# A change to a kernel

A Trainium2 kernel in raw Bass. Each change is traced through the code before it is run; then its result is given, and at the end why.

## The inputs

From the reference program:

~~~python
D_MODEL = 1024
BATCH = 1
SEQ = 512
DEPTH = 2
GRID_W = 64
EPS = 1e-6
Q_BLOCK = 128
ROPE_THETA = 10000.0
NEG_INF = -1e30
N_GROUPS = 4
GROUP_WIDTH = D_MODEL // N_GROUPS
MIX_WIDTH = N_GROUPS * GROUP_WIDTH
D_FF = 256 * ((8 * D_MODEL // 3 + 255) // 256)
NA_HEAD_DIM = 64
NA_HEADS = GROUP_WIDTH // NA_HEAD_DIM
NA_KH = 8
NA_KW = 16
MLA_HEADS = 4
MLA_V = GROUP_WIDTH // MLA_HEADS
MLA_NOPE = 64
MLA_ROPE = 32
MLA_Q_RANK = D_MODEL // 4
MLA_KV_RANK = D_MODEL // 8
DIFF_HEADS = 4
DIFF_V = GROUP_WIDTH // DIFF_HEADS
DIFF_QK = DIFF_V // 2
GQA_HEADS = 4
GQA_KV_HEADS = 2
GQA_DIM = GROUP_WIDTH // GQA_HEADS
T5_BUCKETS = 32
T5_MAX_DIST = 128
A_IN = 3 * NA_HEADS * NA_HEAD_DIM
B_IN = MLA_Q_RANK + MLA_KV_RANK + MLA_ROPE
C_IN = 3 * DIFF_HEADS * DIFF_V
D_IN = (GQA_HEADS + 2 * GQA_KV_HEADS) * GQA_DIM
IN_WIDTH = A_IN + B_IN + C_IN + D_IN
IN_SPLITS = [A_IN, A_IN + B_IN, A_IN + B_IN + C_IN]
DEPTH_2 = 1
D_MIX = D_MODEL
D_GROUP = D_MIX // 4
HEAD_DIM = 64
def setup_inputs(seed=0):
    out = dict(first_inputs(seed))
    for name, value in second_inputs(seed + 1).items():
        if name != "x":
            out[name + "_2"] = value
    return out
def setup_inputs(seed=0):
    import zlib
    import numpy as np
    out = dict(_drawn_inputs(seed))
    spreads = {}
    factors = {'na_q_norm': 2.801,
     'na_k_norm': 3.006,
     'mla_q_lat_norm': 3.06,
     'mla_q_norm': 3.273,
     'mla_k_norm': 2.911,
     'diff_q_norm': 3.804,
     'diff_k_norm': 3.815,
     'gqa_q_norm': 3.039,
     'b_forget_2': 46.28,
     'rwkv_w2_2': 8.0,
     'rwkv_a0_2': 4.501,
     'rwkv_a2_2': 4.441,
     'rwkv_ln_g_2': 5.867,
     'rwkv_ln_b_2': 8.0,
     'lru_conv_b_2': 4.053,
     'lru_b_a_2': 64.0,
     'lru_b_x_2': 50.524}
    for name, (base, spread) in spreads.items():
        noise = np.random.default_rng([zlib.crc32(name.encode()), seed]).standard_normal(out[name].shape)
        drawn = base * np.exp(spread * noise) if base else spread * noise
        out[name] = jnp.asarray(drawn.astype(out[name].dtype))
    for name, factor in factors.items():
        out[name] = (out[name] * factor).astype(out[name].dtype)
    return out
~~~

## The kernel

This version passes the check below. Parts that the changes do not touch are left out, as marked.

~~~python
from contextlib import ExitStack
import numpy as np
import concourse.bass as bass
from concourse import mybir
F32 = mybir.dt.float32
F32R = mybir.dt.float32r
ALU = mybir.AluOpType
ACT = mybir.ActivationFunctionType
AX = mybir.AxisListType
P = 128
D = 1024
S = 512
DEPTH = 2
# ... lines 14 to 20 left out
T = S // P
HEADS = 4
# ... lines 23 to 81 left out
MIXERS = ["na", "diff", "gqa", "mla"]
MIX_AT = {"na": 0, "mla": 1, "diff": 2, "gqa": 3}
MIX_END = {m: max(u for u, x in enumerate(UNITS) if x[0] == m) for m in MIXERS}
# ... lines 85 to 99 left out
TURNS = ([("na", t, None) for t in range(T)] + [("lat", t, EVERY * t) for t in range(T)] +
         [("diff", t, EVERY * (T + t)) for t in range(T)] + [("gqa", t, GQ_TURN + EVERY * t) for t in range(T)] +
         [("up", m, UP + EVERY * m) for m in range(2 * T)] + [("mla", m, ML_TURN + EVERY * m) for m in range(2 * T)] +
         [("y " + m, j, MIX_END[m] + GN_TURN) for m in MIXERS for j in range(2)])
TURNS.sort(key=lambda x: -1 if x[2] is None else x[2])
# ... lines 105 to 111 left out
assert all(len({TURNS[n][0] for n in x}) == 1 for at, x in TURNS_BY_STEP.items() if at is not None)
def nth(step, first, every, n):
    k, rest = divmod(step - first, every)
    return k if rest == 0 and 0 <= k < n else None
# ... lines 116 to 156 left out
N_CHUNK = S // CHUNK
# ... lines 158 to 162 left out
                  ("ln_g", G), ("ln_b", G), ("lora_w", G), ("w_a", P), ("w_x", P)):
    SMALL[_name] = sum(n for _, n in SMALL.values()), _n
N_SMALL_CONST = SMALL["ln_g"][0]
# ... lines 166 to 172 stand in the diff
          "key_root": 14, "decay_logs": 14, "decay_exps": 15, "key": 15, "beta": 16, "features": 17}
assert BESIDE["features"] < N_FOX + 2
def at_layer(l, per_layer, n):
    return l * per_layer + n
def build_program(nc, A, out):
    ctx = ExitStack()
    with ctx:
        place = [(nc.sbuf_base + 63) // 64 * 64]
        def sb(name, shape, dtype=F32, at=None):
            size = 4 * int(np.prod(shape[1:]))
            if at is None:
# ... lines 184 to 186 left out
        def sem(name):
            return ctx.enter_context(nc.semaphore(name))
# ... lines 189 to 244 left out
        bank = [ctx.enter_context(nc.psum_tensor(f"bank{b}", [P, S], F32)) for b in range(8)]
        SCORE, TURNED, MIXED, MISC = 0, 2, 4, 6
# ... lines 247 to 253 left out
        OPERAND_2 = DEPTH * 3 * KD
# ... lines 255 to 284 left out
        y_split = sem("y_split")
# ... lines 286 to 348 left out
        rw_r, rw_k, rw_v, rw_lora = rw_mix[:, 0:2], rw_mix[:, 2:4], rw_mix[:, 4:6], rw_mix[:, 6, :]
        rw_ld, rw_cum, rw_a, rw_kk = (tiles(work, 14 + 2 * j, 2) for j in range(4))
        rw_inv, rw_prev, rw_dec = (tiles(work, 2 * j, 2) for j in range(3))
        rw_alpha, rw_beta, rw_kappa = (tiles(t5_flat, 2 * j, 2) for j in range(3))
        rw_norm = rw_kappa
        rw_rho, rw_bonus, rw_key = rw_r, rw_cum, rw_ld
        states = wide[:, FQ_T * S:FQ_T * S + 3 * P].rearrange("p (z n) -> p z n", z=3)
        tail = t5_flat[:, 6 * S:6 * S + 2 * N_CHUNK].rearrange("p (j g) -> p j g", j=2)
        bonus = t5_flat[:, 6 * S + 2 * N_CHUNK:6 * S + 2 * N_CHUNK + T * HEADS].rearrange("p (t h) -> p t h", t=T)
        v_tok, alpha_tok, beta_tok = (tokens(work, 2 * j) for j in range(3))
        kappa_tok, y_tok, y_sq = (tokens(work, 14 + 2 * j) for j in range(3))
# ... lines 360 to 383 left out
        fox_taken = sem("fox_taken")
# ... lines 385 to 387 left out
        turn2_copied = sem("turn2_copied")
# ... lines 389 to 412 left out
        kk_least = sem("kk_least")
        kk_root = sem("kk_root")
        decay_logs = sem("decay_logs")
# ... lines 416 to 421 stand in the diff
        level_u = [sem(f"level_u{par}") for par in range(2)]
        level_u_ready = [sem(f"level_u_ready{par}") for par in range(2)]
        level_done = [sem(f"level_done{par}") for par in range(2)]
# ... lines 425 to 460 left out
        def _(sp):
# ... lines 462 to 500 left out
            with sp.Fori(0, DEPTH) as l:
# ... lines 502 to 511 left out
            def load_columns2(n, w, pieces):
                load_columns(DEPTH, n, w, pieces)
            for n, pieces in enumerate(IN2_PANELS):
                if n == 2:
                    sp.wait_ge(x_ready, 4 * DEPTH + 1)
# ... lines 517 to 532 left out
        def _(pool):
# ... lines 534 to 543 left out
            with pool.Fori(0, DEPTH) as l:
# ... lines 545 to 556 left out
            add_squares(4 * DEPTH)
        @block.tensor
        def _(pe):
# ... lines 560 to 567 left out
            def root_sums(n, spread_too=True):
                pe.wait_ge(ones_ready, 1)
                pe.wait_ge(sq_added, (n + 1) * (KD - 1))
                for t in range(T):
                    last = pe.matmul(bank[MISC][:, t:t + 1], sq_sum[:, t * P:(t + 1) * P], ones[:, 0:1], start=True, stop=True)
                last.then_inc(ssq_ready, 1)
                pe.wait_ge(diag_ready, n + 1)
                if spread_too:
                    for t in range(T):
                        cut = slice(t * P, (t + 1) * P)
                        last = pe.matmul(bank[MISC + 1][:, cut], ones[:, :], diag[:, cut], start=True, stop=True)
                    last.then_inc(spread_done, 1)
                else:
                    pe.nop().then_inc(spread_done, 1)
            def product(to, left, right, n, ready=None, hid=None):
                for k in range(n):
                    if ready is not None:
                        pe.wait_ge(h_ready, ready + k + 1)
                    if hid is not None and k in (0, n - 1):
# ... lines 587 to 591 left out
            def h_parts(cut=slice(None)):
                return [lambda k, x=x: x[:, k, cut] for x in (h_hi, h_lo)]
            def w_parts(i, k, n, cut, a=0):
                return [lambda k_, x=x: x[:, k_, cut] for x in parts(i, k, n, a)]
            def split(l, i, more=0):
                pe.wait_ge(split_ready[i % 2], used(l, i, more) + 2)
            def gate_up(l, i, b, g, more=0, ready=None):
                split(l, i, more)
                pe.wait_ge(pair_free, g + 1)
                for j in range(2):
                    last = product(bank[2 * b + j][:, :], w_parts(i, KD, P, slice(None), j * D), h_parts(), KD,
                                   ready if j == 0 else None)
                last.then_inc(gate_up_done, 1)
            def down(l, i, b, d, hid_count, more=0):
                split(l, i, more)
                pe.wait_ge(down_added, d + 1)
                product(bank[MIXED + b][:, :], w_parts(i, KH, P, slice(None)),
# ... lines 609 to 627 left out
            def project(l):
                for n, (a, w) in enumerate(IN_CHUNKS):
# ... lines 630 to 634 left out
                    for t in range(T):
# ... lines 636 to 638 left out
                        product(bank[m % 4][:, 0:w], h_parts(slice(t * P, (t + 1) * P)), w_parts(i, KD, w, slice(None)), KD,
# ... lines 640 to 642 left out
            def turn(l, n):
                kind, t, _ = TURNS[n]
                if n >= 2:
                    freed, count = turns_freed(n - 2)
                    pe.wait_ge({"turn": turn_copied, "up": up_copied, "y": y_split}[freed],
                               at_layer(l, {"turn": N_TP, "up": 2 * T, "y": 2 * len(MIXERS)}[freed], count))
                b = bank[MISC + n % 2]
# ... lines 650 to 661 left out
                else:
                    mixer = MIXERS.index(kind[2:])
                    pe.wait_ge(gn_scaled, at_layer(l, len(MIXERS), mixer + 1))
# ... lines 665 to 679 left out
            def operands(mixer, h, i):
                cut = slice(i * P, (i + 1) * P)
# ... lines 682 to 689 left out
                return qk_T[b:b + n, q, cut], qk_T[b:b + n, k, :]
# ... lines 691 to 694 left out
            def attention(l):
                pe.wait_ge(proj_copied, at_layer(l, N_PROJ, N_PROJ))
                for step in range(N_U + GN_COPY):
# ... lines 698 to 719 left out
                    if step - 3 in OUTPUTS:
# ... lines 721 to 725 left out
                        for t in range(T):
                            last = pe.matmul(bank[MIXED + v % 2][:, 0:HD], probsT[:, v % 2, t * P:(t + 1) * P],
# ... lines 728 to 731 left out
            def project_out(l, first, split_all, done, added, count):
                pe.wait_ge(y_split, split_all)
                for c in range(D // PW):
                    split(l, first + c)
                    for j in range(PW // P):
# ... lines 737 to 739 left out
                        product(bank[d % 4][:, :], w_parts(first + c, KD, PW, slice(j * P, (j + 1) * P)), h_parts(), KD)\
                            .then_inc(done, 1)
            with pe.Fori(0, DEPTH) as l:
# ... lines 743 to 745 left out
                project_out(l, PAN_OUT, at_layer(l, 2 * len(MIXERS), 2 * len(MIXERS)), out_done, out_added,
# ... lines 747 to 749 left out
            def project2():
                for m, (n, kind, at, t) in enumerate(IN2_STEPS):
                    if t == 0:
                        split(DEPTH, n)
# ... lines 754 to 759 left out
                    if kind == "tok":
                        last = product(bank[m % 4][:, 0:G], h_parts(slice(t * P, (t + 1) * P)),
                                       w_parts(n, KD, G, slice(None)), KD, ready)
                    else:
                        last = product(bank[m % 4][:, :], w_parts(n, KD, P if kind == "lora" else G,
                                                                  slice(t * P, (t + 1) * P)), h_parts(), KD, ready)
                    last.then_inc(in2_done, 1)
                    if m == 3:
# ... lines 768 to 777 stand in the diff
            def lru_gate_products(ct):
                if ct:
                    pe.wait_ge(lru_acts, 1)
                else:
                    pe.wait_ge(lru_conv, 1)
                for g, name in enumerate(("w_a", "w_x")):
                    for par in range(2):
                        rows_ = slice(par * HD, (par + 1) * HD)
                        last = pe.matmul(bank[MISC + g][rows_, :], small(name)[rows_, ct * HD:(ct + 1) * HD],
                                         lru_xc[rows_, ct, :], start=True, stop=True)
                last.then_inc(lru_gates, 1)
            def rwkv_rates(ct):
# ... lines 790 to 794 left out
                cut = slice(ct * P, (ct + 1) * P)
                for g in range(2):
                    rows_ = slice(g * RW_LORA, (g + 1) * RW_LORA)
                    last = pe.matmul(bank[MISC + g][:, :], small("lora_w")[rows_, cut], rw_lora[rows_, :],
                                     start=True, stop=True)
                last.then_inc(lora_up, 1)
            def rwkv_key_sums():
                pe.wait_ge(kk_sq, 1)
                pe.wait_ge(rates_ready, 2)
                for ct in range(2):
                    last = pe.matmul(bank[MISC + ct][:, :], small("head_ones"), rw_norm[:, ct, :], start=True, stop=True)
# ... lines 806 to 814 left out
            def fox():
# ... lines 816 to 818 left out
                for step in range(N_FOX + 2):
                    u = step
                    if u < N_FOX:
# ... lines 822 to 825 left out
                        b, cut = h % 2 * HD, slice(i * P, (i + 1) * P)
                        s = bank[SCORE + u % 2][:, 0:n]
                        pe.matmul(s, feat2[b:b + HD, FQ_T + h // 2, cut], feat2[b:b + HD, FK_T + h // 2, 0:n],
                                  start=True, stop=False)
                        pe.wait_ge(cum_ready, h + 1)
                        pe.matmul(s, cum_sel[:, h, cut], ones_wide[0:HEADS, 0:n], start=False, stop=False)
# ... lines 832 to 834 left out
                    if 0 <= u < N_FOX:
# ... lines 836 to 843 left out
                    if 0 <= u < N_FOX:
                        h, i = FOX_UNITS[u]
                        pe.wait_ge(fox_T, u + 1)
                        if u >= 2:
                            pe.wait_ge(fox_taken, u - 1)
                        for t in range(i + 1):
                            last = pe.matmul(bank[MIXED + u % 2][:, 0:HD], probsT[:, u % 2, t * P:(t + 1) * P],
                                             tok2[:, t, TOK_V + h * HD:TOK_V + (h + 1) * HD], start=(t == 0), stop=(t == i))
# ... lines 852 to 858 stand in the diff
                        h, i = FOX_UNITS[u]
                        n = (i + 1) * P
                        if u >= 2:
# ... lines 862 to 866 left out
                    if 0 <= u < N_FOX:
# ... lines 868 to 874 left out
                    u = step - 3
                    if 0 <= u < N_FOX:
                        h, i = FOX_UNITS[u]
# ... lines 878 to 904 stand in the diff
                    cut = slice(c * P, (c + 1) * P)
                    if c:
                        pe.wait_ge(y_ready, c)
                    for par in range(2):
                        rows_ = slice(par * HD, (par + 1) * HD)
                        for b, right in ((par, rw_alpha), (2 + par, rw_rho)):
                            for j, left in enumerate((rw_beta, rw_kappa)):
                                for pair in range(2):
                                    o = (2 * j + pair) * P
# ... lines 914 to 919 stand in the diff
                            o = slice(q * P, (q + 1) * P)
                            last = pe.transpose(bank[LEVEL_U[par]][:, o], level_T[:, o], ident[:, :])
                        last.then_inc(level_u[par], 1)
# ... lines 923 to 927 left out
                    for v in range(1, LEVELS):
                        for par in range(2):
                            pe.wait_ge(inverse_ready[par], c * LEVELS + v)
                            for q in (2 * par, 2 * par + 1):
                                o = slice(q * P, (q + 1) * P)
                                last = pe.matmul(bank[LEVEL_U[par]][:, o], level_T[:, o], inverse[:, o], start=True, stop=True)
                            last.then_inc(level_u[par], 1)
                        for par in range(2):
                            pe.wait_ge(level_u_ready[par], c * (LEVELS - 1) + v)
                            for q in (2 * par, 2 * par + 1):
                                o = slice(q * P, (q + 1) * P)
# ... lines 939 to 955 left out
                    for half in range(2):
                        g = 2 * c + half
                        rows_ = slice(half * HD, (half + 1) * HD)
                        pe.wait_ge(wu_ready, c + 1)
                        pe.wait_ge(state_ready, g + 1)
                        for q in range(HEADS):
                            h, pair, par = head_of(q)
                            feat = slice(par * HD, (par + 1) * HD)
# ... lines 964 to 968 left out
                        for q in range(HEADS):
                            h, pair, par = head_of(q)
                            o = bank[0][par * HD:(par + 1) * HD, pair * HD:(pair + 1) * HD]
                            head = slice(h * HD, (h + 1) * HD)
# ... lines 973 to 975 left out
                    for q in range(HEADS):
                        h, pair, par = head_of(q)
                        head = slice(h * HD, (h + 1) * HD)
                        feat = slice(par * HD, (par + 1) * HD)
                        o = bank[2 + par][:, pair * HD:(pair + 1) * HD]
                        pe.matmul(o, pairs_r[:, par, (2 + pair) * P:(3 + pair) * P], v_tok[:, c, head], start=True, stop=False)
                        for half in range(2):
                            rows_ = slice(half * HD, (half + 1) * HD)
# ... lines 984 to 987 left out
                                      start=False, stop=False, skip_group_check=True)
                        last = pe.matmul(o, pairs_r[:, par, pair * P:(pair + 1) * P], sa_tok[:, q * HD:(q + 1) * HD],
                                         start=False, stop=True)
# ... lines 991 to 1004 stand in the diff
            pe.wait_ge(x_ready, 4 * DEPTH + 3)
            for t in range(T):
# ... lines 1007 to 1015 left out
        def _(act):
# ... lines 1017 to 1019 left out
            def norm_in(n, first=None, later=None):
                if first is None:
                    act.wait_ge(x_ready, n + 1)
                for k in range(KD):
                    if first is not None:
# ... lines 1025 to 1029 left out
                    if k == KD - 1 and later is not None:
# ... lines 1031 to 1051 left out
            def ffn(l, f):
                c = 0 if f == 1 else 2
                n_norm = at_layer(l, 4, c)
                for half in range(2):
# ... lines 1056 to 1058 left out
                    def tile(j, i, next_):
                        at = bass.ds(i * (2 * S) + j * S, S) if i is not None else slice(j * S, (j + 1) * S)
                        turn_ = 0 if i is None else i * 2
                        more = 0 if i is None else i
# ... lines 1063 to 1101 left out
            def out_splits(l, first, done, count, after):
                for c in range(D // PW + 2):
# ... lines 1104 to 1107 left out
                    elif after is not None and c == D // PW:
# ... lines 1109 to 1121 left out
            def turn_copy(l, n):
                kind, t, _ = TURNS[n]
                act.wait_ge(turned, at_layer(l, N_TURNED, n + 1))
                whole = bank[MISC + n % 2]
# ... lines 1126 to 1130 left out
                cut = slice(t * P, (t + 1) * P)
                if kind == "lat":
                    for j in range(2):
                        act.activation(lat_T[:, j, cut], b[:, j, :], ACT.Copy, scale=col("mla_q_lat_norm", j))
                    last = act.activation(lat_T[:, 2, cut], b[:, 2, :], ACT.Copy, scale=col("mla_kv_lat_norm"))
                elif kind == "gqa":
                    last = act.copy(qk_T[:, GQ_T:GQ_T + 3, cut], b[:, 0:3, :])
# ... lines 1138 to 1140 left out
                else:
                    o = NA_T if kind == "na" else DF_T
                    act.activation(qk_T[:, o:o + 2, cut], b[:, 0:2, :], ACT.Copy, scale=col(kind + "_q_norm"))
                    last = act.activation(qk_T[:, o + 2:o + 4, cut], b[:, 2:4, :], ACT.Copy, scale=col(kind + "_k_norm"))
                last.then_inc(turn_copied, 1)
            def attention(l):
                act.wait_ge(lam_dots, at_layer(l, 1, 1))
                act.activation(lam[:, 0:2], lam[:, 0:2], ACT.Exp).then_inc(lam_exps, 1)
                for step in range(N_U + GN_COPY + 1):
                    for n, mixer in enumerate(MIXERS):
                        if step == MIX_END[mixer] + GN_COPY:
                            for j in range(2):
                                m = turn_at("y " + mixer, j)
                                act.wait_ge(turned, at_layer(l, N_TURNED, m + 1))
                                act.activation(h_hi[:, 2 * MIX_AT[mixer] + j, :], bank[MISC + m % 2][:, :], ACT.Copy,
# ... lines 1156 to 1174 left out
                    if step == UP_END:
                        act.nop().then_inc(hi_ready[PAN_LAT % 2], 1)
# ... lines 1177 to 1179 left out
                    for n, mixer in enumerate(MIXERS):
                        if step == MIX_END[mixer] + GN_ROOT:
                            act.wait_ge(gn_mean, at_layer(l, len(MIXERS), n + 1))
# ... lines 1183 to 1185 left out
            with act.Fori(0, DEPTH) as l:
# ... lines 1187 to 1208 left out
            def project2():
                norm_root(4 * DEPTH)
                act.drain()
                for m, (n, kind, at, t) in enumerate(IN2_STEPS):
# ... lines 1213 to 1225 left out
                    if (m + 1 == N_IN2 or IN2_STEPS[m + 1][0] != n) and n + 2 < len(IN2_PANELS):
                        split(DEPTH, n + 2, in2_width(n + 2))
# ... lines 1228 to 1236 left out
            def lru_sigmoids(ct):
                act.wait_ge(lru_gates, ct + 1)
                act.activation(lru_r[:, ct, :], bank[MISC][:, :], ACT.Sigmoid, bias=col2("lru_b_a_2", ct))
                act.activation(lru_i[:, ct, :], bank[MISC + 1][:, :], ACT.Sigmoid, bias=col2("lru_b_x_2", ct))\
# ... lines 1241 to 1260 left out
            def rwkv_sigmoids(ct):
                act.wait_ge(lora_up, ct + 1)
                act.activation(rw_ld[:, ct, :], bank[MISC][:, :], ACT.Sigmoid, bias=col2("rwkv_w0_2", ct))
                act.activation(rw_a[:, ct, :], bank[MISC + 1][:, :], ACT.Sigmoid, bias=col2("rwkv_a0_2", ct))\
# ... lines 1265 to 1284 left out
            def fox():
                for step in range(N_FOX + 1):
                    u = step
                    if u < N_FOX:
# ... lines 1289 to 1302 left out
            def stick():
                for step in range(N_FOX + 2):
                    u = step
                    if u < N_FOX:
# ... lines 1307 to 1317 left out
                    if 0 <= u < N_FOX:
# ... lines 1319 to 1324 left out
                    if u >= 0:
                        n = (FOX_UNITS[u][1] + 1) * P
                        act.wait_ge(sb_turned, u + 1)
# ... lines 1328 to 1346 stand in the diff
                    for v in range(1, LEVELS):
                        for par in range(2):
                            o = slice(par * 2 * P, (par + 1) * 2 * P)
                            act.wait_ge(level_u[par], c * LEVELS + v + 1)
                            act.copy(level_U[:, o], bank[LEVEL_U[par]][:, o]).then_inc(level_u_ready[par], 1)
                    act.wait_ge(wu_done, c + 1)
                    act.copy(w_T, bank[4][:, 0:G])
                    act.copy(u_tok, bank[5][:, 0:G]).then_inc(wu_ready, 1)
                act.wait_ge(yn_mean, 1)
                inverse_root(gn_rs[:, :, :], gn_ms[:, :, :]).then_inc(yn_root, 1)
            norm_in(4 * DEPTH, OPERAND_2)
# ... lines 1358 to 1370 stand in the diff
        @block.vector
        def _(dve):
            dve.memset(ones[:, :], 1.0).then_inc(ones_ready, 1)
            dve.nop().then_inc(pair_free, 2)
            dve.nop().then_inc(down_added, 2)
            for s in range(2):
                dve.nop().then_inc(split_ready[s], 1)
# ... lines 1378 to 1382 left out
            dve.nop().then_inc(x_ready, 1)
# ... lines 1384 to 1396 left out
            def norm_in(first, gain=None, later=None):
                gained(first, 0, gain)
                for k in range(KD):
# ... lines 1400 to 1402 left out
                    if k == KD - 1 and later is not None:
# ... lines 1404 to 1411 left out
            def norm_root(n, spread_too=True):
                dve.wait_ge(ssq_ready, n + 1)
                dve.tensor_scalar(mean_sq[:, :], bank[MISC][:, 0:T], 1.0 / D, EPS, ALU.mult, ALU.add).then_inc(mean_ready, 1)
# ... lines 1415 to 1418 left out
                if spread_too:
                    dve.wait_ge(spread_done, n + 1)
                    dve.tensor_copy(rstd, bank[MISC + 1][:, :])
# ... lines 1422 to 1465 left out
            def ffn(l, f):
                c = 0 if f == 1 else 2
                n_norm = at_layer(l, 4, c)
                for half in range(2):
# ... lines 1470 to 1472 left out
                    def tile(j, i, next_):
                        at = bass.ds(i * (2 * S) + j * S, S) if i is not None else slice(j * S, (j + 1) * S)
                        turn_ = 0 if i is None else i * 2
                        more = 0 if i is None else i
# ... lines 1477 to 1484 left out
                    def add(c, i):
                        turn_ = KD - 2 if i is None else i * 2
                        dve.wait_ge(down_done, d + turn_ + c + 1)
                        x = x_flat[:, bass.ds(i * (2 * S) + c * S, S)] if i is not None else xT[:, KD - 2 + c, :]
                        dve.scalar_tensor_tensor(x, bank[MIXED + c][:, :], 0.5, x, ALU.mult, ALU.add).then_inc(down_added, 1)
# ... lines 1490 to 1500 left out
                dve.nop().then_inc(x_ready, 1)
# ... lines 1502 to 1602 left out
            def mla_scale(l, t, j):
# ... lines 1604 to 1613 left out
                dve.nop().then_inc(prepared, 1)
            def prepare(l, step):
                t = nth(step, GQ_SUM, EVERY, T)
                if t is not None:
# ... lines 1618 to 1620 left out
                t = nth(step, GQ_SCALE, EVERY, T)
                if t is not None:
                    seg_scale(l, "gqa", t)
                t = nth(step, ML_SUM, 2 * EVERY, T)
                if t is not None:
                    mla_squares(l, t)
                t = nth(step, ML_SUM + 1, 2 * EVERY, T)
                if t is not None:
                    mla_sums(t)
                m = nth(step, ML_SCALE, EVERY, 2 * T)
                if m is not None:
                    mla_scale(l, *divmod(m, 2))
                if step == UP_END + 1:
                    dve.wait_ge(hi_ready[PAN_LAT % 2], used(l, PAN_LAT) + 1)
                    dve.nop().then_inc(split_ready[PAN_LAT % 2], 1)
# ... lines 1636 to 1654 left out
            def attention(l):
                dve.wait_ge(bias_ready, at_layer(l, 1, 1))
                for step in range(N_U + GN_COPY + 1):
                    for n, mixer in enumerate(MIXERS):
                        if step == MIX_END[mixer] + GN_COPY:
                            for j in range(2):
                                dve.wait_ge(y_hi_ready, at_layer(l, 2 * len(MIXERS), 2 * n + j + 1))
                                k = 2 * MIX_AT[mixer] + j
                                dve.scalar_tensor_tensor(h_lo[:, k, :], bank[MISC + turn_at("y " + mixer, j) % 2][:, :],
                                                         mix_gain(mixer, j), h_hi[:, k, :].bitcast(F32),
                                                         ALU.mult, ALU.subtract).then_inc(y_split, 1)
# ... lines 1666 to 1686 left out
                    if step - 3 in OUTPUTS:
# ... lines 1688 to 1695 left out
                        dve.tensor_scalar(mixed[:, MIXERS.index(mixer) % 2, i, h * HD:(h + 1) * HD],
                                          bank[MIXED + v % 2][:, 0:HD], share[:, at:at + 1], None, ALU.mult)\
                            .then_inc(mix_taken, 1)
                    prepare(l, step)
                    for n, mixer in enumerate(MIXERS):
# ... lines 1701 to 1716 left out
                        if step == MIX_END[mixer] + GN_SCALE:
                            dve.wait_ge(gn_root, at_layer(l, len(MIXERS), n + 1))
# ... lines 1719 to 1725 left out
            def project_out(l, first, done, added, count, after):
                for c in range(2):
                    split(l, first + c, PAN)
                for c in range(D // PW):
# ... lines 1730 to 1735 left out
                    elif after is not None and c + 2 == D // PW:
                        split(l, after, PAN)
                dve.drain()
                dve.nop().then_inc(x_ready, 1)
# ... lines 1740 to 1743 left out
            with dve.Fori(0, DEPTH) as l:
# ... lines 1745 to 1761 left out
            def project2():
                for m, (n, kind, at, t) in enumerate(IN2_STEPS):
# ... lines 1764 to 1782 left out
                    if (m + 1 == N_IN2 or IN2_STEPS[m + 1][0] != n) and n + 2 < len(IN2_PANELS):
                        split(DEPTH, n + 2, KD * sum(w for _, w in IN2_PANELS[n + 2]))
            def mixed_parts(m, k):
                for j in range(2):
                    dve.wait_ge(y_hi_ready, at_layer(DEPTH, 2 * len(MIXERS), m + j + 1))
                    dve.tensor_tensor(h_lo[:, k + j, :], bank[MISC + j][:, :], h_hi[:, k + j, :].bitcast(F32), ALU.subtract)\
                        .then_inc(y_split, 1)
# ... lines 1790 to 1797 left out
            def lru_conv_of(ct):
# ... lines 1799 to 1805 left out
                if ct:
                    dve.drain()
                    dve.nop().then_inc(lru_conv, 1)
                    dve.tensor_copy(lru_sp[:, 0:2], col2("lru_lambda_2", 0, 2)).then_inc(lru_lam, 1)
            def lru_log_a():
# ... lines 1811 to 1821 left out
                dve.nop().then_inc(lru_la, 1)
# ... lines 1823 to 1846 left out
            def rwkv_shift(j):
# ... lines 1848 to 1853 left out
                if j == 6:
                    dve.drain()
                    dve.nop().then_inc(rw_mixed, 1)
# ... lines 1857 to 1861 left out
            def rwkv_key_least():
                dve.wait_ge(kk_ss, 1)
                for ct in range(2):
                    last = dve.tensor_scalar(rw_norm[:, ct, :], bank[MISC + ct][:, :], 1e-12, None, ALU.max)
                last.then_inc(kk_least, 1)
            def rwkv_decay_logs():
# ... lines 1868 to 1875 left out
                dve.nop().then_inc(decay_logs, 1)
# ... lines 1877 to 1882 left out
            def rwkv_beta():
# ... lines 1884 to 1886 left out
                dve.tensor_tensor(rw_beta, rw_kk, rw_a, ALU.mult)
                dve.drain()
            def rwkv_features():
                dve.wait_ge(decay_exps, 1)
                for ct in range(2):
                    dve.scalar_tensor_tensor(rw_bonus[:, ct, :], rw_r[:, ct, :], col2("rwkv_r_k_2", ct), rw_key[:, ct, :],
                                             ALU.mult, ALU.mult)
                dve.tensor_tensor(rw_alpha, rw_kk, rw_prev, ALU.mult)
                dve.tensor_tensor(rw_beta, rw_beta, rw_inv, ALU.mult)
                dve.tensor_tensor(rw_kappa, rw_key, rw_inv, ALU.mult)
# ... lines 1897 to 1900 left out
                dve.nop().then_inc(rw_feats, 1)
# ... lines 1902 to 1913 left out
            def fox():
                for step in range(N_FOX + 2):
                    u = step
                    if u < N_FOX:
# ... lines 1918 to 1926 left out
                    if u >= 0:
# ... lines 1928 to 1932 left out
                        dve.tensor_scalar(mixed[:, 0, i, h * HD:(h + 1) * HD], bank[MIXED + u % 2][:, 0:HD],
                                          share[:, u % 4:u % 4 + 1], None, ALU.mult).then_inc(fox_taken, 1)
# ... lines 1935 to 1939 left out
            def stick():
                for step in range(N_FOX + 3):
                    u = step
                    if u < N_FOX:
                        i = FOX_UNITS[u][1]
                        n, cut = (i + 1) * P, slice(i * P, (i + 1) * P)
# ... lines 1946 to 1950 left out
                        dve.tensor_tensor(keep[:, cut], keep[:, cut], small("strict_mul"), ALU.mult)
# ... lines 1952 to 1959 left out
                        dve.tensor_tensor(rest[:, cut], rest[:, cut], small("strict_add"), ALU.add).then_inc(sb_logit, 1)
                    u = step - 3
                    if u >= 0:
# ... lines 1963 to 1972 stand in the diff
                        dve.tensor_tensor(to[:, par, :].rearrange("p (z t) -> p z t", z=4),
                                          bank[b][:, :].rearrange("p (z t) -> p z t", z=4), across(small(mask), 4), ALU.mult)
                    def level(v, par):
                        z = slice(par * 2 * P, (par + 1) * 2 * P)
# ... lines 1977 to 1979 left out
                    def less(to, par, one, x):
                        z = slice(par * 2 * P, (par + 1) * 2 * P)
                        view = lambda y: y[:, z].rearrange("p (z t) -> p z t", z=2)
                        dve.tensor_tensor(view(to), across(ident[:, :], 2) if one else view(to), view(x), ALU.subtract)
                    for par in range(2):
                        masked(pairs_a, par, par, "strict_T")
# ... lines 1986 to 1991 stand in the diff
                    for par in range(2):
                        less(inverse_T, par, True, level_T)
                    dve.drain()
                    for v in range(LEVELS):
                        for par in range(2):
# ... lines 1997 to 2001 left out
                            if v == 0:
                                dve.drain()
                                dve.nop().then_inc(inverse_ready[par], 1)
                        for par in range(2 if v else 0):
# ... lines 2006 to 2010 left out
                            dve.nop().then_inc(inverse_ready[par], 1)
                    for half in range(2):
                        g = 2 * c + half
                        rows_ = slice(half * HD, (half + 1) * HD)
                        dve.wait_ge(wu_ready, c + 1)
                        dve.wait_ge(sa_done, g + 1)
                        for par in range(2):
                            o = slice(par * P, (par + 1) * P)
# ... lines 2019 to 2028 left out
                    for par in range(2):
                        y = y_tok[:, c, :].rearrange("p (z a n) -> p a z n", z=2, a=2)[:, par]
# ... lines 2031 to 2033 left out
            def rwkv_out():
                y = y_tok.rearrange("p t (h n) -> p (t h) n", h=HEADS)
# ... lines 2036 to 2050 left out
                dve.tensor_tensor(sq, v, spread(bonus.rearrange("p t h -> p (t h)"), HD), ALU.mult)
# ... lines 2052 to 2054 left out
                dve.tensor_tensor(y_tok, y_tok, across(small("ln_g"), T), ALU.mult)
                dve.drain()
                dve.tensor_tensor(y_tok, y_tok, across(small("ln_b"), T), ALU.add)
                dve.drain()
                dve.tensor_tensor(y_tok, y_tok, y_sq, ALU.add)
            dve.wait_ge(cols2_loaded, 16)
            norm_root(4 * DEPTH)
            project2()
# ... lines 2063 to 2072 stand in the diff
            mixed_parts(4, 4)
            project_out(DEPTH, PAN2_OUT, out2_done, out2_added, 0, None)
            norm_out(4 * DEPTH + 1, "final_g_2", col2)
# ... lines 2076 to 2117 left out
def lay_out(inputs):
# ... lines 2119 to 2122 left out
    def columns(v, n):
        v = np.tile(v, (1, max(1, P * n // v.shape[1])))
        return v.reshape(DEPTH, n, P).transpose(0, 2, 1)
    arrays["cols"] = np.ascontiguousarray(np.concatenate([columns(a[k], n) for k, (_, n) in COLS.items()], 2))
    arrays["first_gain"] = np.ascontiguousarray(np.concatenate([a["ffn1_norm"], a["norm_g_2"]], 0)
                                                .reshape(DEPTH + 1, KD, P).transpose(0, 2, 1))
    init = np.array([[0.8 - 0.6 * np.exp(-0.3 * l)] for l in range(DEPTH)])
    given = {"lambda_init": init.astype(np.float32), "one_less_init": (1.0 - init).astype(np.float32),
             "diff_lambda": a["diff_lambda"].reshape(DEPTH, -1)}
    arrays["rows"] = np.ascontiguousarray(np.concatenate([given.get(k, a.get(k)) for k in ROWS], 1))
    rpb = a["na_rpb"]
    rel = np.zeros((DEPTH, 2, GRID_W, HEADS, NA_M, GRID_W), np.float32)
# ... lines 2135 to 2139 left out
    arrays["na_rel"] = rel.reshape(DEPTH, P, HEADS, NA_M * GRID_W)
# ... lines 2141 to 2163 left out
~~~

## The check

Each version is built for the chip and then run in the instruction-level simulator with its race detector on. The run must end, and the outputs must be finite and agree with the reference within bounds. A version can fail by a data race, a semaphore race, a deadlock, NaN or inf, wrong values, a read of memory that it has not written, or a refusal by the build. The simulator fills memory that was never written with NaN and refuses most reads of bytes that still belong to an earlier tile.

## Change 1, to the kernel above

~~~diff
--- before.py
+++ after.py
@@ -166,7 +166,10 @@
 assert sum(SMALL["w_x"]) <= HEADS * NA_M * GRID_W
 FOX_UNITS = [(h, i) for h in range(HEADS) for i in range(T)]
 N_FOX = len(FOX_UNITS)
-N_TURN2 = 14
+TURN2_FOX, TURN2_RWKV = 0, 2
+TURN2_STICK = TURN2_RWKV + 2 * T
+TURN2_OUT = TURN2_STICK + 2
+BESIDE_STICK = {"fox": 1, "rwkv": 4, "bonus": 4 + 2 * T}
 BESIDE = {"conv": 0, "softplus": 2, "gates": (2, 4), "sigmoids": (3, 5), "shift": 2, "log_a": 6, "exps": 7, "room": 8,
           "root": 9, "scan": 10, "lru_hi": 11, "lru_lo": 12,
           "tanh": 6, "rates": (7, 9), "rate_sigmoids": (8, 10), "key_squares": 11, "key_sums": 12, "key_least": 13,
@@ -416,6 +419,7 @@
         decay_exps = sem("decay_exps")
         rw_feats = sem("rw_feats")
         bonus_done = sem("bonus_done")
+        bonus_taken = sem("bonus_taken")
         tok_copied = sem("tok_copied")
         pairs_done = sem("pairs_done")
         level_ready = [sem(f"level_ready{par}") for par in range(2)]
@@ -768,10 +772,11 @@
                         root_sums(4 * DEPTH)
             def turn_tokens(n, parts):
                 if n >= 2:
-                    if 4 <= n - 2 < 12:
-                        pe.wait_ge(turn2_copied, n - 2 - 4 + 1)
+                    if TURN2_RWKV <= n - 2 < TURN2_STICK:
+                        pe.wait_ge(turn2_copied, n - 2 - TURN2_RWKV + 1)
                     else:
-                        pe.wait_ge(y_split, at_layer(DEPTH, 2 * len(MIXERS), n - 2 + 1))
+                        m = n - 2 if n - 2 < TURN2_RWKV else n - 2 - 2 * T
+                        pe.wait_ge(y_split, at_layer(DEPTH, 2 * len(MIXERS), m + 1))
                 for j, part in enumerate(parts):
                     last = pe.transpose(bank[MISC + n % 2][:, j * P:(j + 1) * P], part, ident[:, :])
                 last.then_inc(turn2, 1)
@@ -852,7 +857,6 @@
                         last.then_inc(fox_mix, 1)
                     beside_fox(step)
             def stick():
-                pe.wait_ge(fox_taken, N_FOX)
                 for step in range(N_FOX + 3):
                     u = step
                     if u < N_FOX:
@@ -878,27 +882,38 @@
                         pe.wait_ge(sb_T, u + 1)
                         if u >= 2:
                             pe.wait_ge(sb_taken, u - 1)
+                        else:
+                            pe.wait_ge(fox_taken, N_FOX - 1 + u)
                         for t in range(i + 1):
                             last = pe.matmul(bank[MIXED + u % 2][:, 0:HD], probsT[:, u % 2, t * P:(t + 1) * P],
                                              tok2[:, t, TOK_SV + h * HD:TOK_SV + (h + 1) * HD], start=(t == 0),
                                              stop=(t == i))
                         last.then_inc(sb_mix, 1)
+                    beside_stick(step)
             def turn_mixed(n, m):
                 pe.wait_ge(gated, n + 1)
                 for j in range(2):
                     turn_tokens(m + j, [mixed[:, n, i, j * P:(j + 1) * P] for i in range(T)])
-            def rwkv_turns(m):
+            def rwkv_turns(t):
                 pe.wait_ge(rw_feats, 1)
-                for t in range(T):
-                    cut = slice(t * P, (t + 1) * P)
-                    turn_tokens(m + 2 * t, [rw_v[:, 0, cut], rw_v[:, 1, cut], rw_alpha[:, 0, cut], rw_alpha[:, 1, cut]])
-                    turn_tokens(m + 2 * t + 1, [rw_beta[:, 0, cut], rw_beta[:, 1, cut], rw_kappa[:, 0, cut],
-                                                rw_kappa[:, 1, cut]])
+                cut, m = slice(t * P, (t + 1) * P), TURN2_RWKV + 2 * t
+                turn_tokens(m, [rw_v[:, 0, cut], rw_v[:, 1, cut], rw_alpha[:, 0, cut], rw_alpha[:, 1, cut]])
+                turn_tokens(m + 1, [rw_beta[:, 0, cut], rw_beta[:, 1, cut], rw_kappa[:, 0, cut], rw_kappa[:, 1, cut]])
+            def rwkv_bonus():
+                pe.wait_ge(turn2_copied, 2 * T)
                 for t in range(T):
                     for ct in range(2):
-                        last = pe.matmul(bank[MIXED][:, t * HEADS:(t + 1) * HEADS], rw_bonus[:, ct, t * P:(t + 1) * P],
+                        last = pe.matmul(bank[MISC][:, t * HEADS:(t + 1) * HEADS], rw_bonus[:, ct, t * P:(t + 1) * P],
                                          small("head_sel")[:, ct * HEADS:(ct + 1) * HEADS], start=(ct == 0), stop=(ct == 1))
                 last.then_inc(bonus_done, 1)
+            def beside_stick(step):
+                if step == BESIDE_STICK["fox"]:
+                    turn_mixed(0, TURN2_FOX)
+                t = nth(step, BESIDE_STICK["rwkv"], 2, T)
+                if t is not None:
+                    rwkv_turns(t)
+                if step == BESIDE_STICK["bonus"]:
+                    rwkv_bonus()
             def rwkv_chunks():
                 pe.wait_ge(tok_copied, 1)
                 for c in range(T):
@@ -914,6 +929,10 @@
                                     last = pe.matmul(bank[b][:, o:o + P], left[rows_, pair, cut], right[rows_, pair, cut],
                                                      start=True, stop=True)
                     last.then_inc(pairs_done, 1)
+                    if c == 0:
+                        pe.wait_ge(bonus_taken, 1)
+                        turn_mixed(1, TURN2_STICK)
+                        pe.wait_ge(y_split, at_layer(DEPTH, 2 * len(MIXERS), 4))
                     for par in range(2):
                         pe.wait_ge(level_ready[par], c + 1)
                         for q in (2 * par, 2 * par + 1):
@@ -991,14 +1010,11 @@
                     last.then_inc(y_done, 1)
             project2()
             fox()
-            turn_mixed(0, 0)
             stick()
-            turn_mixed(1, 2)
-            rwkv_turns(4)
             rwkv_chunks()
             pe.wait_ge(gated, 3)
             for j in range(2):
-                turn_tokens(12 + j, [y_tok[:, i, j * P:(j + 1) * P] for i in range(T)])
+                turn_tokens(TURN2_OUT + j, [y_tok[:, i, j * P:(j + 1) * P] for i in range(T)])
             pe.wait_ge(lru_done, 2)
             project_out(DEPTH, PAN2_OUT, at_layer(DEPTH, 2 * len(MIXERS), 6), out2_done, out2_added, 0)
             root_sums(4 * DEPTH + 1)
@@ -1328,19 +1344,22 @@
                         if u >= 2:
                             act.wait_ge(sb_mix, u - 1)
                         act.copy(probsT[:, u % 2, 0:n], bank[TURNED + u % 2][:, 0:n]).then_inc(sb_T, 1)
+                    beside_stick(step)
             def mixed_copies(m, k):
                 for j in range(2):
                     act.wait_ge(turn2, m + j + 1)
                     act.copy(h_hi[:, k + j, :], bank[MISC + (m + j) % 2][:, :]).then_inc(y_hi_ready, 1)
-            def rwkv():
-                for t in range(T):
+            def beside_stick(step):
+                if step == BESIDE_STICK["fox"]:
+                    mixed_copies(TURN2_FOX, 0)
+                t = nth(step, BESIDE_STICK["rwkv"], 2, T)
+                if t is not None:
                     for j, (x, y) in enumerate(((v_tok, alpha_tok), (beta_tok, kappa_tok))):
-                        m = 4 + 2 * t + j
+                        m = TURN2_RWKV + 2 * t + j
                         act.wait_ge(turn2, m + 1)
                         act.copy(x[:, t, :], bank[MISC + m % 2][:, 0:G])
                         act.copy(y[:, t, :], bank[MISC + m % 2][:, G:2 * G]).then_inc(turn2_copied, 1)
-                act.drain()
-                act.nop().then_inc(tok_copied, 1)
+            def rwkv():
                 for c in range(T):
                     act.wait_ge(fromv_done, c + 1)
                     act.copy(from_v, bank[7][:, 0:G]).then_inc(fromv_ready, 1)
@@ -1358,13 +1377,14 @@
             act.wait_ge(cols2_loaded, 16)
             project2()
             fox()
-            mixed_copies(0, 0)
             act.preload_act_table_set("natural_log_exp_and_others")
             stick()
-            mixed_copies(2, 2)
+            act.drain()
+            act.nop().then_inc(tok_copied, 1)
+            mixed_copies(TURN2_STICK, 2)
             rwkv()
             act.wait_ge(gated, 3)
-            mixed_copies(12, 4)
+            mixed_copies(TURN2_OUT, 4)
             out_splits(DEPTH, PAN2_OUT, out2_done, 0, None)
             norm_in(4 * DEPTH + 1)
             norm_root(4 * DEPTH + 1)
@@ -1963,10 +1983,14 @@
                         h, i = FOX_UNITS[u]
                         dve.wait_ge(sb_mix, u + 1)
                         dve.tensor_copy(mixed[:, 1, i, h * HD:(h + 1) * HD], bank[MIXED + u % 2][:, 0:HD]).then_inc(sb_taken, 1)
+                    if step == BESIDE_STICK["fox"] + 1:
+                        mixed_parts(0, 0)
+                    if step == BESIDE_STICK["bonus"] + 1:
+                        dve.wait_ge(bonus_done, 1)
+                        dve.tensor_copy(bonus, bank[MISC][:, 0:T * HEADS].rearrange("p (t h) -> p t h", t=T))\
+                            .then_inc(bonus_taken, 1)
             def rwkv_chunks():
                 dve.memset(states[:, 0, :], 0.0).then_inc(state_ready, 1)
-                dve.wait_ge(bonus_done, 1)
-                dve.tensor_copy(bonus, bank[MIXED][:, 0:T * HEADS].rearrange("p (t h) -> p t h", t=T))
                 for c in range(T):
                     dve.wait_ge(pairs_done, c + 1)
                     def masked(to, par, b, mask):
@@ -1986,6 +2010,8 @@
                     dve.drain()
                     for par in range(2):
                         level(0, par).then_inc(level_ready[par], 1)
+                    if c == 0:
+                        mixed_parts(2, 2)
                     for par in range(2):
                         masked(pairs_r, par, 2 + par, "incl_T")
                     dve.drain()
@@ -2063,10 +2089,8 @@
             forget_cum_sums()
             fox()
             gate(mixed[:, 0], TOK_FG)
-            mixed_parts(0, 0)
             stick()
             gate(mixed[:, 1], TOK_SG)
-            mixed_parts(2, 2)
             rwkv_chunks()
             rwkv_out()
             gate(y_tok, TOK_RG)
~~~

### Trace

1. Hunks in order.
 - Constants: `N_TURN2` goes. `TURN2_FOX`=0, `TURN2_RWKV`=2, `TURN2_STICK`=10, `TURN2_OUT`=12; side work at stick steps 1, 4/6/8/10, 12.
 - New semaphore `bonus_taken`.
 - `turn_tokens`: new map from turn number to the release of bank 6 or 7.
 - PE stick: the initial `fox_taken` wait goes, replaced by waits at mixes 0 and 1; `beside_stick` is added.
 - `rwkv_turns(t)` does one t; `rwkv_bonus` writes bank 6 instead of bank 4.
 - PE chunks: at c=0 it takes `bonus_taken`, turns 10 and 11, and a `y_split` wait.
 - PE tail: final turns are 12 and 13.
 - ACT: `beside_stick` copies to h_hi 0,1 and the token buffers; `tok_copied` comes right after stick; turns 10 and 11 are copied afterwards.
 - DVE: `mixed_parts(0, 0)` at step 2, bonus copy at step 13, `mixed_parts(2, 2)` in chunk 0; the old places go.

2. Turn numbers and releases. Base of `y_split` is 16. n=0,1 have no wait. n=2: n-2=0, m=0, `y_split` 17. n=3: 18. n=4: `turn2_copied` 1; n=9: 6; n=10: 7; n=11: 8. n=12: n-2=10, m=10-8=2, `y_split` 19; n=13: 20. The producers: `mixed_parts(0, 0)` gives 17,18; `mixed_parts(2, 2)` gives 19,20; `mixed_parts(4, 4)` gives 21,22. Rwkv turn m=2+2t+j gives copy count 2t+j+1. Every count names the previous turn of the same bank. `bank[MISC + j]` in `mixed_parts` fits since 0, 10 and 12 are all even.

3. Turns 0 and 1 have no release wait. Could fox's side work still hold bank 6 or 7? `pe.wait_ge(gated, n + 1)` needs gate 0, issued on DVE after the whole of fox, including `rwkv_key_least`, the last printed MISC reader there. ACT's last printed MISC readers, the rate sigmoids, feed the rates that `rwkv_key_sums` awaits through `rates_ready`. That closes it.

4. Removed `fox_taken` wait, PSUM side. Mix u=0 writes bank 4, whose last fox use is u=14, freed at count 15; `N_FOX - 1 + u` is 15. For u=1, bank 5, unit 15, count 16. Both exact. Scores in banks 0 and 1: before leaving fox, PE waits `fox_T` 16, and that copy derives from the exponentials of those scores, so their reads are over. Banks 2 and 3: the same `fox_T` count marks their copies.

5. Removed wait, SBUF side. ACT may write `probsT[:, 0]` at stick u=0 earlier than before. It waits `sb_turned` 1, which PE gives after fox's mix matmuls; the Trainium skill states that matmuls start and complete in program order, so the old readers are finished. Could ACT's step 0 now overtake DVE's fox steps 16-17 on some shared buffer? ACT's output at step 0 is on omitted lines. `features` at step 17 comes at or around the final `fox_taken`. No printed line shows an overlap, so none is charged.

6. Deadlock, early part. PE step 1 needs `gated` 1, already issued before DVE stick. ACT ends step 1 waiting `turn2` 1,2, given by PE step 1. DVE ends step 2 waiting `y_hi_ready` 17,18 from ACT step 1. PE step 4 waits `y_split` 17,18 from DVE step 2. Each dependency points to a strictly earlier or equal step, with PE first within a step.

7. Middle and last trips. PE step 6 turn 4 waits `turn2_copied` 1, turn 5 waits 2; ACT gives both at step 4. PE step 10 turns 8,9 wait 5,6, from ACT step 8. PE step 12 waits 8, from ACT step 10. ACT step s transposes come from unit s-2, which PE emits at step s at the latest. DVE step 13 waits `bonus_done`, from PE step 12. ACT runs steps 0-17, covering 10; DVE runs 0-18, covering 13. No cycle.

8. Bonus in bank 6. Turn 8 was the last there; `turn2_copied` 8 covers turns 8 and 9. The four t groups lie in separate columns and run one after another, so a later `start=True` clears bits only, not the finished sums. DVE reads PSUM fp32 and writes SBUF, which is legal. Its source `rw_bonus = rw_cum` is work 16-17. The ACT copies write v, alpha and beta at work 0-5 and kappa at 14-15, so they miss it. `y_tok` is work 16-17, first written in chunks after DVE has waited `bonus_done`.

9. Token copies during stick. Work 0-5 held inv, prev and dec, and 14-15 held ld/key. All are consumed by features, and `rw_feats` precedes turn 2. Whether `keep`, `rest` or another stick buffer sits in work 0-5 or 14-15 cannot be read: their allocations are omitted. Likewise for the `bonus` slot, which is now written during stick.

10. `tok_copied` is earlier: it used to follow turns 2,3, hence `gated` 2. Chunk 0 of PE writes banks 0-3 at once. Scores 14 and 15 were read before their transposes, since PE waited `sb_T` 16 for the last mix. Banks 2,3 are read by ACT's `probsT` copies, which the same `sb_T` covers. Banks 4,5 may still be read by DVE's steps 17 and 18, but the pair loop addresses only `par` and `2 + par`. Later bank users come after turn_mixed(1), which waits `gated` 2. Closed.

11. Chunk 0 handshake. PE: `pairs_done` 1, `bonus_taken` 1, `gated` 2, turns 10,11, then `y_split` 20. DVE: `pairs_done` 1, pairs_a, level 0, `level_ready`, then waits `y_hi_ready` 19,20. ACT: `tok_copied`, waits `turn2` 11,12, copies, and only then waits `fromv_done`. PE reaches the turns without needing `level_ready`, so it moves. Bank 6 is free through `bonus_taken`, bank 7 through `turn2_copied` 8. Any level or from_v use of banks 6,7 comes after the `y_split` 20 wait, so both readers are through.

12. mixed[:,1] is now read by PE while DVE writes `pairs_a` and `level_T`. An alias between these would race; the allocations are omitted, and nothing printed shows one. h_hi/h_lo tiles 2,3 were formerly filled before the chunks and had to survive them, so chunk buffers do not lie there. `states` is memset after DVE waited `sb_mix` 16, so PE has finished stick.

13. Names: ACT's `beside_stick` is defined after `stick` but before the call. No printed line still uses `N_TURN2`. Rwkv_out on DVE reads v_tok through ACT's drain, `tok_copied`, then `pairs_done`. The final turns wait 19,20 and `gated` 3, consistent.

14. Weighing: no printed line gives a fault. The riskiest new accesses are the shared MISC banks, closed by `pe.wait_ge(bonus_taken, 1)` and the `y_split` 20 wait, and the early banks 0-3, closed by `sb_T`. What stays open is hidden aliasing between stick or chunk scratch and the token buffers or `mixed`; if it existed, a data race would come first. The forecast is a pass.

Verdict before the run: it passes the check (chance of passing: 77 in 100).

### Result

The version passed the check.

## Why change 1 passed

A near version deadlocked:

~~~text
DeadlockException: Deadlock detected!
simulate(): machine quiescent with 44 timeline(s) still parked — deadlock:
  core 0 I-13131: parked on SemWait { wait: SyncWait { sync_type: semaphore, id: 218, ant_name: Some("pairs_done"), wait_mode: sem_ge_imm, wait_value: Some(1), wait_reg: None }, receive_overhead_ns: 7 }
  core 0 I-13688: parked on SemWait { wait: SyncWait { sync_type: semaphore, id: 96, ant_name: Some("barrier_Pool_Activation_PE_DVE_SP_gather"), wait_mode: sem_ge_imm, wait_value: Some(4), wait_reg: None }, receive_overhead_ns: 8 }
[cut]
~~~

From that version to this one:

~~~diff
--- before.py
+++ after.py
@@ -858,5 +858,4 @@
                     beside_fox(step)
             def stick():
-                pe.wait_ge(fox_taken, N_FOX)
                 for step in range(N_FOX + 3):
                     u = step
@@ -884,4 +883,6 @@
                         if u >= 2:
                             pe.wait_ge(sb_taken, u - 1)
+                        else:
+                            pe.wait_ge(fox_taken, N_FOX - 1 + u)
                         for t in range(i + 1):
                             last = pe.matmul(bank[MIXED + u % 2][:, 0:HD], probsT[:, u % 2, t * P:(t + 1) * P],
@@ -1360,6 +1361,4 @@
                         act.copy(y[:, t, :], bank[MISC + m % 2][:, G:2 * G]).then_inc(turn2_copied, 1)
             def rwkv():
-                act.drain()
-                act.nop().then_inc(tok_copied, 1)
                 for c in range(T):
                     act.wait_ge(fromv_done, c + 1)
@@ -1381,4 +1380,6 @@
             act.preload_act_table_set("natural_log_exp_and_others")
             stick()
+            act.drain()
+            act.nop().then_inc(tok_copied, 1)
             mixed_copies(TURN2_STICK, 2)
             rwkv()
~~~

The riskiest place is the hand-over from stick to chunk 0. PE's `rwkv_chunks` begins with `pe.wait_ge(tok_copied, 1)`, and only afterwards, at c == 0, issues turns 10 and 11 through `turn_mixed(1, TURN2_STICK)`. ACT's `mixed_copies(TURN2_STICK, 2)` waits for `turn2` 11 and 12, which only those turns give.

In the near version the `tok_copied` increment stood at the head of ACT's `rwkv()`, after `mixed_copies`. PE waited for `tok_copied`, ACT for `turn2` 11, and DVE for the first pair products. The message prints that last wait: `pairs_done` with value 1. The part shown, which is cut, does not print the PE and ACT waits, but the code fixes them.

This version places `act.drain()` and `act.nop().then_inc(tok_copied, 1)` straight after `stick()`. The copies of turns 2 to 9 are already issued there. PE then issues the pairs, takes `bonus_taken` and `gated` 2, and issues the turns. ACT copies them, and DVE's `mixed_parts(2, 2)` raises `y_split` to 20, which PE awaits next. The rule comes from the code's wait order: an increment must not stand behind a wait that its own waiter satisfies only after it has waited for that increment.

Banks 6 and 7 are held by `bonus_taken` and `turn2_copied` 8, and then by `y_split` 20.

The trace in hindsight. The forecast was right. Step 11 decided it: it lists `tok_copied` before ACT's wait for `turn2` 11 and 12, and finds that PE reaches the turns without `level_ready`. The near version breaks exactly that order. Step 10 covers the earlier release of PE into banks 0 to 3. The doubts of steps 5, 9 and 12 about aliasing among stick scratch, token buffers, `bonus`, `mixed` and chunk buffers rested on left-out allocations; the pass settles them for the simulated run only, and a chip was not run.

To carry over. When work is moved behind a wait on one engine, check that every increment this wait needs stands, on its own engine, before any wait for the moved work; here `tok_copied` had to precede ACT's wait for turns 10 and 11.
